# A change to a kernel

A Trainium2 kernel in raw Bass. Each change is traced through the code before it is run; then its result is given, and at the end why.

## The inputs

From the reference program:

~~~python
D_MODEL = 1024
BATCH = 1
SEQ = 512
DEPTH = 2
N_EVEN = (DEPTH + 1) // 2
N_ODD = DEPTH // 2
M_WIDTH = D_MODEL // 2
M_HEADS = 4
M_HEAD_DIM = M_WIDTH // M_HEADS
M_CONV = 4
QKV_BLOCK = 4
M_CHUNK = 64
S_WIDTH = D_MODEL // 2
S_GROUP = 16
S_GROUPS = S_WIDTH // S_GROUP
S_STATE = 64
DT_MIN = 1e-3
DT_MAX = 1e-1
IN_EVEN = 2 * M_WIDTH + S_WIDTH
MIX_EVEN = M_WIDTH + S_WIDTH
H_EXPAND = 128
H_HEADS = D_MODEL // H_EXPAND
H_WIDTH = H_HEADS * H_EXPAND
H_CHUNK = 64
IN_ODD = 4 * H_WIDTH
D_FF = -(-8 * D_MODEL // (3 * 256)) * 256
EPS = 1e-6
GRID_W = 64
CHUNK = 128
Q_BLOCK = 128
N_HEADS = 8
N_KV_HEADS = 2
HEAD_DIM = 64
GQA_GROUP = N_HEADS // N_KV_HEADS
ATTN_WIDTH = N_HEADS * HEAD_DIM
KV_WIDTH = N_KV_HEADS * HEAD_DIM
SG_HEADS = 8
SG_HEAD_DIM = 64
SG_WIDTH = SG_HEADS * SG_HEAD_DIM
MIX_WIDTH = ATTN_WIDTH + SG_WIDTH
IN_WIDTH = ATTN_WIDTH + 2 * KV_WIDTH + 2 * SG_WIDTH
D_FF_2 = 2816
CONV_W = 3
ROPE_THETA = 10000.0
_drawn_inputs = setup_inputs
def setup_inputs(seed=0):
    out = dict(first_inputs(seed))
    for name, value in second_inputs(seed + 1).items():
        if name != "x":
            out[name + "_2"] = value
    return out
def setup_inputs(seed=0):
    import zlib
    import numpy as np
    out = dict(_drawn_inputs(seed))
    spreads = {}
    factors = {'ab_conv_b': 3.871,
     'ab_a_re': 8.0,
     'ab_b_glu': 8.0,
     'c_lb_raw': 7.497,
     'q_norm_g_2': 7.096,
     'k_norm_g_2': 7.112,
     'sg_norm_g_2': 6.507,
     'sg_b_2': 3.343,
     'conv_b_2': 5.971}
    for name, (base, spread) in spreads.items():
        noise = np.random.default_rng([zlib.crc32(name.encode()), seed]).standard_normal(out[name].shape)
        drawn = base * np.exp(spread * noise) if base else spread * noise
        out[name] = __import__('jax').numpy.asarray(drawn.astype(out[name].dtype))
    for name, factor in factors.items():
        out[name] = (out[name] * factor).astype(out[name].dtype)
    return out
~~~

## The kernel

This version passes the check below. Parts that the changes do not touch are left out, as marked.

~~~python
from contextlib import ExitStack, contextmanager
import numpy as np
import concourse.bass as bass
from concourse import mybir
F32 = mybir.dt.float32
F32R = mybir.dt.float32r
ALU = mybir.AluOpType
ACT = mybir.ActivationFunctionType
AX = mybir.AxisListType
P = 128
SEQ = 512
D = 1024
KD = D // P
TT = SEQ // P
D_FF = 2816
KF = D_FF // P
EPS = 1e-6
UNITS = 8 * TT
MIX_AT = (4, 6, 8, 10)
SHARE_AT = (12, 20, 28)
LAST_GELU_AT = 4
SCORE_BANKS = ((2, 3, 4), (0, 1, 4))
VALUE_BANKS = ((0, 1), (2, 3))
# ... lines 24 to 30 stand in the diff
GROUP = 3
SLAB_K = 8
DOWN = [8, 8, KF - 16]
M_HEADS = 4
GATE_ROW = 32
GATE_COLS = GATE_ROW + M_HEADS
GATE_SIZE = 2 * GATE_ROW
GLU_BANKS = (0, 1, 2, 0)
SCORE_ORDER = (0, 1, 3, 2)
SCORE_PLACES = ((4, 0), (5, 0), (6, 0), (5, 3 * P))
WEIGHT_AT = (0, 4 * P, 7 * P, 9 * P)
TOP_BANKS = (7, 3, 7, 3)
TURN_BANKS = (3, 3, 4, 5)
PROJ_BANKS = (0, 1, 2, 3, 6, 7, 0, 1)
GROUPS, GW, STATE = 32, 16, 64
STEP = 8
CH = SEQ // STEP
C_HEADS = 8
C_CHUNK = 64
HEAD = 64
TWO_PI = float(2 * np.pi)
PI_HIGH = 6.28125
PI_MID = float(np.float32(2 * np.pi - 6.28125))
PI_LOW = float(2 * np.pi - 6.28125 - np.float64(np.float32(2 * np.pi - 6.28125)))
ROUND = 1.5 * 2.0 ** 23
HUGE = 3.0e38
PI_IN = 3.1415925
ROWS = {}
def plan_rows():
    at = 0
    for name, count in (("norm", 64), ("attn_norm", 16), ("ffn_norm", 16), ("conv_w", 16), ("conv_b", 4),
                        ("mh_gain", 4), ("skip", 4), ("s5_d", 4),
                        ("b_glu", 4), ("lb_raw", 16), ("c_gain", 8), ("attn_gain", 8), ("sg_gain", 8),
                        ("q_norm", 2), ("k_norm", 2), ("sg_norm", 8),
                        ("a_re", 32), ("a_im", 32), ("pad", 8), ("up_conv", 2 * 4 * 2 * KF)):
        ROWS[name] = at
        at += count
    return at
N_ROWS = plan_rows()
GAINS = ROWS["attn_norm"]
ROW_BLOCKS = -(-N_ROWS // P)
def constants():
    k = np.arange(P)
    zid = np.zeros((P, 2 * P), np.float32)
    zid[k, P + k] = 1
    lead = np.concatenate([zid, np.ones((P, P), np.float32)], 1)
# ... lines 77 to 92 left out
    sin = (np.sin(ang) * np.where(upper, 1, -1)[:, None]).astype(np.float32)
    partner = np.where(upper, k - 16, k + 16)
    turn = (k[:, None] == partner[None, :]).astype(np.float32)
    block = (k[:, None] // HEAD == k[None, :] // HEAD).astype(np.float32)
    late = np.concatenate([cos, sin, turn, block], 1)
    return {"lead": lead, "early": np.ascontiguousarray(early), "late": late}
class Count:
    def __init__(self):
        self.seen, self.shift = {}, {}
    def __call__(self, sem, by=1):
        self.seen[sem.name] = self.seen.get(sem.name, 0) + by
        return self.now(sem)
    def now(self, sem):
        value = self.seen.get(sem.name, 0)
        return value if sem.name not in self.shift else self.shift[sem.name] + value
    @contextmanager
    def loop(self, eng, times, per):
        before = dict(self.seen)
# ... lines 111 to 114 left out
        turn = {k: v - before.get(k, 0) for k, v in self.seen.items() if v != before.get(k, 0)}
        want = {sem.name: by for sem, by in per}
        assert turn == want, f"per turn {turn}, not {want}"
        for k, v in want.items():
            self.seen[k] += (times - 1) * v
def program(nc, a):
    ctx = ExitStack()
    with ctx:
# ... lines 123 to 130 left out
        def sem(name):
            return ctx.enter_context(nc.semaphore(name))
# ... lines 133 to 159 left out
        tmp = place("tmp", [P, 4, SEQ])
# ... lines 161 to 198 left out
        s5_flat = tmp[:, 2:4].rearrange("p t n -> p (t n)")
# ... lines 200 to 206 left out
        s5_t = tmp[:, 0:2].rearrange("p t n -> p (t n)").rearrange("p (g c) -> p g c", g=GROUPS)
# ... lines 208 to 211 left out
        s5_w = tmp[:].rearrange("p t (g c) -> p t g c", c=CH)
# ... lines 213 to 216 left out
        xc = tmp
# ... lines 218 to 223 left out
        weights = [m(f"weights{h}", [P, 10 * P], kb) for h, kb in enumerate((0, 24, 64.25, 48.25))]
        num_tok = [m(f"num_tok{h}", [P, TT, P + 1], kb) for h, kb in enumerate((5.25, 29.25, 69.5, 32))]
# ... lines 226 to 231 left out
        gate_terms = tmp[:, 0, 0:12 * 32].rearrange("p (m e g) -> p m e g", m=12, e=4)
# ... lines 233 to 249 left out
        cos, sin = late[:, 0:SEQ], late[:, SEQ:2 * SEQ]
        turn, halves = late[:, 2 * SEQ:2 * SEQ + P], late[:, 2 * SEQ + P:2 * SEQ + 2 * P]
        qa = m("qa", [P, 5, SEQ], 6)
# ... lines 253 to 264 left out
        prob = tmp
# ... lines 266 to 271 left out
        ua_lo = m("ua_lo", [P, 4, SEQ], 8, F32R)
        oa = m("oa", [P, SEQ], 16)
        ua_sum = sq_sum
        oa_sum = m("oa_sum", [P, SEQ], 46)
        part_sq = m("part_sq", [P, SEQ], 54)
        share_all = mixed
        inv_ua = m("inv_ua", [P, SEQ], 48)
        inv_oa = m("inv_oa", [P, SEQ], 50)
        sq_w = m("sq_w", [P, KD, SEQ], 18)
        head_dev = small[:, 64:64 + 40]
        head_scale = small[:, 152:152 + 40]
        gate_dev = small[:, 104:104 + 32]
        top_score = small[:, 136:140]
        shift = small[:, 140:144]
        total = small[:, 192:208]
        share = small[:, 208:224]
        part_dev = small[:, 224:232]
        part_inv = small[:, 232:240]
        bank = [ctx.enter_context(nc.psum_tensor(f"bank{b}", [P, 512], F32)) for b in range(8)]
        us_dram = nc.dram_tensor("us_dram", [4 * P, STEP, CH], F32, kind="Internal").ap()
        ys_dram = nc.dram_tensor("ys_dram", [4 * P, STEP, CH], F32, kind="Internal").ap()
        bank_free = [sem(f"bank{b}_free") for b in range(8)]
        raw_full = [sem(f"raw{s}_full") for s in range(RING)]
        hi_done = sem("hi_done")
        lo_done = sem("lo_done")
        slab_done = sem("slab_done")
        lead_in, early_in, gains_in, rows_in, rows_in_fast = (
            sem(k) for k in ("lead_in", "early_in", "gains_in", "rows_in", "rows_in_fast"))
        x_in = [sem(f"x{t}_in") for t in range(TT)]
        s5_rows_in, s5_b_in, s5_c_in, lstm_in = (sem(k) for k in ("s5_rows_in", "s5_b_in", "s5_c_in", "lstm_in"))
        x_dev_ready, x_hat_ready, x_hat_turned, x_raw_turned, x_ready = (
            sem(k) for k in ("x_dev_ready", "x_hat_ready", "x_hat_turned", "x_raw_turned", "x_ready"))
        s5_rows_turned = sem("s5_rows_turned")
        gains_turned, par_turned, par_ready = sem("gains_turned"), sem("par_turned"), sem("par_ready")
        eps_ready = sem("eps_ready")
        sq_ready, sum_ready, stat_ready, std_ready = (sem(k) for k in ("sq_ready", "sum_ready", "stat_ready", "std_ready"))
        inv_ready, scale_ready, pool_step, pool_part = (sem(k) for k in ("inv_ready", "scale_ready", "pool_step", "pool_part"))
        h_high, h_ready, hid_ready = (sem(k) for k in ("h_high", "h_ready", "hid_ready"))
        act_for_dve, dve_for_act = sem("ffn_scalar_to_vector"), sem("ffn_vector_to_scalar")
        bank_scaled = sem("bank_scaled")
        vector_step = sem("vector_step")
        scalar_step = sem("scalar_step")
        def signals(name):
            return {k: sem(f"{name}_{k}") for k in ("pe_to_vector", "pe_to_scalar", "vector_to_pe",
                                                     "scalar_to_pe", "vector_to_scalar", "scalar_to_vector")}
        prep = {k: sem(f"prep_{k}") for k in ("pe_to_scalar", "vector_to_pe", "scalar_to_pe", "vector_to_scalar", "scalar_to_vector")}
        hgrn = signals("hgrn")
        s5_c_turned, s5_cx_ready, s5_c_ready = (sem(k) for k in ("s5_c_turned", "s5_cx_ready", "s5_c_ready"))
        s5 = {k: sem(f"s5_{k}") for k in ("pe_to_vector", "pe_to_scalar", "vector_to_pe", "scalar_to_pe")}
        qk_squared, qk_in, qk_summed, qk_rooted, qk_inverted, qk_spread, qk_partner, k_turned, q_turned = (
            sem(f"qk_{k}") for k in ("squared", "in", "summed", "rooted", "inverted", "spread", "partner", "k", "q"))
        k_swapped, v_in, v_turned, v_copied = (sem(k) for k in ("k_swapped", "v_in", "v_turned", "v_copied"))
        vv_in, sgw_turned, sgw_copied, vv_turned, vv_copied, vv_summed, vv_rooted, vv_normal, gate_mixed, gated_ready = (
            sem(k) for k in ("vv_in", "sgw_turned", "sgw_copied", "vv_turned", "vv_copied", "vv_summed", "vv_rooted",
                             "vv_normal", "gate_mixed", "gated_ready"))
        score_ready, max_ready, exp_ready, prob_turned, head_done = (
            sem(k) for k in ("score_ready", "max_ready", "exp_ready", "prob_turned", "head_done"))
        last_gelu = sem("last_gelu")
        copied_by_scalar, copied_by_vector = sem("prob_copied_by_scalar"), sem("prob_copied_by_vector")
        q_roped, q_high, share_ready, share_spread = (sem(k) for k in ("q_roped", "q_high", "share_ready", "share_spread"))
        ua_high, ua_split, ua_summed, oa_ready, oa_high, oa_split, oa_squared, oa_summed = (
            sem(k) for k in ("ua_high", "ua_split", "ua_summed", "oa_ready", "oa_high", "oa_split", "oa_squared", "oa_summed"))
        laid_out, conv_done, xc_ready, value_out, gates_out, proj_out, proj_in = (
            sem(f"lstm_{k}") for k in ("laid_out", "conv_done", "xc_ready", "value_out", "gates_out", "proj_out", "proj_in"))
        soft_ready, tops_ready, stab_ready, low_row, column_out, top_out, diag_ready, weight_ready, scored, weighed = (
            sem(f"lstm_{k}") for k in ("soft_ready", "tops_ready", "stab_ready", "low_row", "column_out", "top_out",
                                       "diag_ready", "weight_ready", "scored", "weighed"))
        num_out, num_in, var_ready, dev_ready, head_scaled, head_turned, skip_ready = (
            sem(f"lstm_{k}") for k in ("num_out", "num_in", "var_ready", "dev_ready", "scaled", "turned", "skip_ready"))
        ys_in, gate_ready, mix_in, mix_high = (sem(k) for k in ("ys_in", "gate_ready", "mix_in", "mix_high"))
        us_stored, us_loaded, us_back, ys_stored, ys_loaded = (sem(k) for k in ("us_stored", "us_loaded", "us_back", "ys_stored", "ys_loaded"))
        late_in, us_ready, ys_ready = sem("late_in"), sem("us_ready"), sem("ys_ready")
        out_turned, out_ready, out_copied, out_stored = (sem(f"out_{k}") for k in ("turned", "ready", "copied", "stored"))
        def cols(w):
            return w.rearrange("(k p) n -> p k n", p=P)
        SIZE = {"ab_in": 12, "ab_glu": 4, "ab_out": 8, "ffn1": 44, "ffn2": 24, "c_in": 32, "c_out": 8,
                "s_in": 14, "s_out": 8, "up": 44, "down": 24}
        parts = [["ab_in", "ab_glu", "ab_out"], ["ffn1", "ffn2"], ["c_in", "c_out"], ["ffn1", "ffn2"],
                 ["s_in", "s_out"], ["up", "down"], ["s_in", "s_out"], ["up", "down"]]
        row_dmas = {gains_in: 0, rows_in: 0, rows_in_fast: 0}
        def block_rows(b):
            return ROWS["a_re"] - P if b == 1 else min(P, N_ROWS - b * P)
        N_SLABS = sum(SIZE[s] for part in parts for s in part)
        def col(name, i=0):
            c = ROWS[name] + i
            return par[:, c:c + 1]
        def col_at(name, i):
            return par[:, bass.ds(i + ROWS[name], 1)]
        def load_rows(queue, landed, src, first):
            at = 0
            while at < src.shape[0]:
                r = (first + at) % P
                k = min(P - r, src.shape[0] - at)
                queue.dma_start(rows[r:r + k, (first + at) // P], src[at:at + k]).then_inc(landed, 16)
                row_dmas[landed] += 1
                at += k
        def load_twice(queue, landed, src, first):
            r, b = first % P, first // P
            for h in range(2):
                queue.dma_start(rows[r:r + src.shape[0], b, HEAD * h:HEAD * h + HEAD], src).then_inc(landed, 16)
# ... lines 372 to 374 left out
        def _(sp):
# ... lines 376 to 387 left out
            def stream(times, slabs, turn):
                if times > 1:
                    with n.loop(sp, times, [(lo_done, slabs)]) as i:
                        turn(i)
                    slab[0] += (times - 1) * slabs
                else:
                    turn(0)
            def plain(w, tiles):
                w = cols(w)
                def turn(i):
                    for t in range(RING):
                        load(w[:, :, bass.ds(i * (RING * P) + t * P, P)])
                stream(tiles // RING, RING, turn)
            def pairs(w, v, at):
                w, v = cols(w), cols(v)
                def turn(i):
# ... lines 404 to 406 left out
                stream(KF // 2, RING, turn)
            def deep(w):
                w = cols(w)
                def turn(i):
# ... lines 411 to 413 left out
                stream(2, RING * len(DOWN), turn)
# ... lines 415 to 424 left out
            def s5_inputs():
                b_re, b_im = (a[k][0].rearrange("g n p -> n g p") for k in ("ab_b_re", "ab_b_im"))
                for v, (first, second) in enumerate(((b_re, b_im), (b_im, b_re))):
                    sp.dma_start(s5_b[0:STATE, v], first).then_inc(s5_b_in, 16)
                    sp.dma_start(s5_b[STATE:P, v], second).then_inc(s5_b_in, 16)
            def s5_outputs():
                c_re, c_im = (a[k][0].rearrange("g p n -> (g p) n").rearrange("(b q) n -> q b n", q=P)
                              for k in ("ab_c_re", "ab_c_im"))
                for v, (first, second) in enumerate(((c_re, c_im), (c_im, c_re))):
# ... lines 434 to 449 left out
            def c():
                w = cols(a["c_w_in"][0])
                def turn(h):
                    for v in (0, 1, 3, 2):
                        load(w[:, :, bass.ds(h * P + v * D, P)])
                stream(C_HEADS, RING, turn)
# ... lines 456 to 477 left out
        def _(pool):
# ... lines 479 to 489 left out
            def add_parts(ready, parts, total, summed, squared=None):
                for j, part in enumerate(parts):
# ... lines 492 to 494 left out
                    done = squared or pool_part
                    ins.then_inc(done, 1)
                    n(done)
                    if j:
                        pool.wait_ge(done, n.now(done))
                        last = nc.gpsimd.tensor_tensor(total[:], total[:], part_sq[:], ALU.add)
                        if j == len(parts) - 1:
                            last.then_inc(summed, 1)
                        else:
                            last.then_inc(pool_part, 1)
                            pool.wait_ge(pool_part, n(pool_part))
            pool.wait_ge(raw_full[RING - 1], 16)
            for key, name in (("attn_norm_g_2", "attn_norm"), ("ffn_norm_g_2", "ffn_norm"), ("ab_conv_b", "conv_b"),
                              ("ab_mh_gain", "mh_gain"), ("ab_skip", "skip"), ("ab_d", "s5_d"), ("ab_b_glu", "b_glu"),
                              ("c_lb_raw", "lb_raw"), ("c_g_gain", "c_gain"), ("attn_out_g_2", "attn_gain"),
                              ("sg_out_g_2", "sg_gain")):
                load_rows(pool, rows_in, a[key].rearrange("l (k p) -> (l k) p", p=P), ROWS[name])
            pool.dma_start(early[:], a["early"]).then_inc(early_in, 16)
            for v, key in enumerate(("ab_wq", "ab_wk", "ab_wv")):
                pool.dma_start(lstm_w4[:, v], a[key][0].rearrange("n d e -> (n d) e").rearrange("(t p) e -> p t e", p=P))\
                    .then_inc(lstm_in, 16)
            w_if = a["ab_w_if"][0].rearrange("(m n e) g -> n m (e g)", n=P // 4, e=4)
            for d in range(4):
                pool.dma_start(lstm_wif[d:P:4].rearrange("p m e g -> p m (e g)"), w_if).then_inc(lstm_in, 16)
            for v in range(2):
                pool.dma_start(lstm_bif[GATE_ROW * v:GATE_ROW * v + M_HEADS, v:v + 1],
                               a["ab_b_if"][0, M_HEADS * v:M_HEADS * v + M_HEADS].unsqueeze(1))\
                    .then_inc(lstm_in, 16)
            pool.wait_ge(us_ready, 1)
            pool.dma_start(us_dram.rearrange("(k p) i c -> p k i c", p=P), us[:]).then_inc(us_stored, 16)
            pool.wait_ge(us_stored, 16)
            by_step = us_dram.rearrange("(g p) i c -> i p g c", p=GW)
            for i in range(STEP):
                k = STEP - 1 - i
                pool.dma_start(u_step[GW * k:GW * k + GW], by_step[i]).then_inc(us_loaded, 16)
            pool.wait_ge(ys_ready, 1)
            by_step = ys_dram.rearrange("(g p) j c -> j p g c", p=GW)
            for j in range(STEP):
                pool.dma_start(by_step[j], ys_step[GW * j:GW * j + GW]).then_inc(ys_stored, 16)
            pool.dma_start(us[:], us_dram.rearrange("(k p) i c -> p k i c", p=P)).then_inc(us_back, 16)
            pool.wait_ge(ys_stored, 16 * STEP)
            pool.dma_start(ys[:], ys_dram.rearrange("(k p) j c -> p k (j c)", p=P)).then_inc(ys_loaded, 16)
            for norms in ((sq_mix,), (sq_in, sq_ffn), (sq_in, sq_mix), (sq_in, sq_ffn), (sq_in,)):
                for sq in norms:
                    add_squares(sq)
            for i in range(2):
                if i:
                    add_squares(tmp, 4)
                pool.wait_ge(x_ready, 8 * (5 + 2 * i))
                pool.dma_start(late[:], a["late"]).then_inc(late_in, 16)
                pool.dma_start(sgw[:], a["sg_w_2"][i].rearrange("h p q -> p h q")).then_inc(late_in, 16)
# ... lines 546 to 551 stand in the diff
        @block.tensor
        def _(pe):
            n = Count()
            at = {"slab": 0, "bank": 0}
            def take(b):
                pe.wait_ge(bank_free[b], n(bank_free[b]))
                return bank[b]
            def product(hi, lo, slabs, tiles, last=None, halfway=None, turn_at=KD // 2, each=None):
                for _ in range(tiles):
                    out = take(at["bank"] % RING)
                    kt = 0
                    for many in slabs:
                        s = at["slab"] % RING
                        pe.wait_ge(lo_done, n(lo_done))
                        for k in range(many):
                            if last and kt == sum(slabs) - 1:
                                pe.wait_ge(*last)
                            if halfway and kt == turn_at:
                                halfway()
                            for w, v in ((w_hi, hi), (w_lo, hi), (w_hi, lo)):
                                mm = nc.tensor.matmul(out[:], w[:, s, k], v[:, kt],
                                                      start=(kt == 0 and w is w_hi and v is hi),
                                                      stop=(kt == sum(slabs) - 1 and v is lo))
                            if each and kt < KD - 1:
                                each(kt)
                            kt += 1
                        mm.then_inc(slab_done, 1)
                        if each:
                            each(KD - 1)
                        at["slab"] += 1
                    at["bank"] += 1
            def products(hi, lo, slabs, tiles, last=None):
                times = tiles // RING
                per = [(lo_done, RING * len(slabs))] + [(bank_free[b], 1) for b in range(RING)]
                if times == 1:
                    product(hi, lo, slabs, RING, last)
                    return
                with n.loop(pe, times, per):
                    product(hi, lo, slabs, RING, last)
                at["slab"] += (times - 1) * RING * len(slabs)
                at["bank"] += (times - 1) * RING
            def spin(out, times):
                for _ in range(times):
                    nc.tensor.matmul(out[:, 0:P], ident, ident, start=True, stop=True)
            def open_group(hi, lo, highs=None, spins=0):
                outs = [take((at["bank"] + t) % RING) for t in range(GROUP)]
# ... lines 598 to 615 left out
            def group(hi, lo, order=range(KD), between=None, before=None, highs=None, spins=0):
                part = open_group(hi, lo, highs, spins=spins)
                for j, k in enumerate(order):
# ... lines 619 to 846 left out
            def out_part(tiles, k, first=False, last=False):
                for b in tiles:
# ... lines 849 to 929 left out
                    mm.then_inc(hgrn["pe_to_vector"], 1)
                def update():
                    u = take(7), take(4)
                    pe.wait_ge(hgrn["scalar_to_pe"], n(hgrn["scalar_to_pe"]))
                    for j in range(7):
                        r = C_CHUNK * (j % 2)
                        mm = nc.tensor.matmul(u[j % 2][:, (j // 2) * P:(j // 2 + 1) * P], c_kt[r:r + C_CHUNK, j // 2],
                                              c_it[r:r + C_CHUNK, j // 2], start=True, stop=True)
                    mm.then_inc(hgrn["pe_to_vector"], 1)
                def read():
                    out = take(5)
                    pe.wait_ge(hgrn["vector_to_pe"], n(hgrn["vector_to_pe"], 2))
                    for t in range(TT):
                        nc.tensor.matmul(out[:, t * P:(t + 1) * P], c_it[:, t], c_s[:, t], start=True, stop=False)
                        for j in (2 * t, 2 * t + 1):
                            if j:
                                mm = nc.tensor.matmul(out[:, j * C_CHUNK:(j + 1) * C_CHUNK], c_state[:, j],
                                                      c_e[:, j * C_CHUNK:(j + 1) * C_CHUNK], start=False, stop=(j % 2 == 1))
                    mm.then_inc(hgrn["pe_to_scalar"], 1)
                def square():
                    out = take(6)
                    pe.wait_ge(hgrn["scalar_to_pe"], n(hgrn["scalar_to_pe"]))
                    nc.tensor.matmul(out[:], ones, c_o[:], start=True, stop=True).then_inc(hgrn["pe_to_scalar"], 1)
                enter(sq_in[:, KD - 1], 8)
                per = [(hgrn["scalar_to_pe"], 2), (hgrn["vector_to_pe"], 3), (lo_done, 4)] + [
                    (bank_free[b], 2 if b in (4, 6, 7) else 1) for b in range(8)]
                with n.loop(pe, C_HEADS - 1, per):
                    for step in (weigh, update, read, square):
                        product(h_hi, h_lo, [KD], 1)
                        step()
                at["slab"] += RING * (C_HEADS - 2)
                at["bank"] += RING * (C_HEADS - 2)
                steps = iter((weigh, update, read, square))
                group(mix_hi, mix_lo, between=lambda: next(steps)())
                product(mix_hi, mix_lo, [KD], 1)
                products(mix_hi, mix_lo, [KD], 4)
                sums(sq_mix)
            def gated(i):
                enter(*((tmp[:, (KD - 1) % 4], 0) if i else (sq_in[:, KD - 1], 8)))
                product(h_hi, h_lo, [KD], 3)
                out = take(4)
                pe.wait_ge(qk_squared, n(qk_squared, 5))
                pe.wait_ge(late_in, n(late_in, 16 * 10))
                for t in range(TT):
                    for j in range(5):
                        c = 2 * (5 * t + j)
# ... lines 976 to 986 stand in the diff
                for t in range(TT):
                    for hh in range(2):
                        c = 2 * (5 * t + 4) + hh
# ... lines 990 to 996 stand in the diff
                nc.tensor.matmul(out[:], swap, qa[:, 4], start=True, stop=True).then_inc(k_swapped, 1)
                out = take(5)
                pe.wait_ge(v_in, n(v_in))
                for t in range(TT):
                    mm = nc.tensor.transpose(out[:, t * P:(t + 1) * P], va[:, t * P:(t + 1) * P], ident)
                mm.then_inc(v_turned, 1)
                for v in range(2):
                    out = take(6 + v)
                    for h in range(4):
                        mm = nc.tensor.transpose(out[:, h * P:(h + 1) * P], sgw[:, 4 * v + h], ident)
                    mm.then_inc(sgw_turned, 1)
                product(h_hi, h_lo, [KD], 2)
                pe.wait_ge(vv_in, n(vv_in))
                for t in range(TT):
                    out = take(4 + t)
                    for f in range(4):
                        mm = nc.tensor.transpose(out[:, f * P:(f + 1) * P], vva[:, f, t * P:(t + 1) * P], ident)
                    mm.then_inc(vv_turned, 1)
                product(h_hi, h_lo, [KD], 2)
                def scores(u):
                    h, t = u // TT, u % TT
                    b = SCORE_BANKS[i][u % 3]
                    out = take(b) if u < LOOK else bank[b]
                    for keys in (k_high, k_low):
                        mm = nc.tensor.matmul(out[:], q_parts[:, h, t * P:(t + 1) * P], keys[:, h // 4],
                                              start=(keys is k_high), stop=(keys is k_low))
                    mm.then_inc(score_ready, 1)
                def mix(j):
                    out = take(5)
                    if j == 0:
                        pe.wait_ge(vv_normal, n(vv_normal))
                        pe.wait_ge(sgw_copied, n(sgw_copied))
                    for t in range(TT):
                        for hh in range(2):
                            mm = nc.tensor.matmul(out[HEAD * hh:HEAD * hh + HEAD, t * P:(t + 1) * P],
                                                  vv_tok[:, t, (2 * j + hh) * HEAD:(2 * j + hh + 1) * HEAD],
                                                  sgw_t[:, 2 * j + hh], start=True, stop=True)
                    mm.then_inc(gate_mixed, 1)
                copied = [0]
                def wait_copies(units):
                    for sem_, by_vector in ((copied_by_scalar, False), (copied_by_vector, True)):
                        more = sum((u in BY_VECTOR) == by_vector for u in range(copied[0], units))
                        if more:
                            pe.wait_ge(sem_, n(sem_, more))
                    copied[0] = units
                def values(j, t, keys):
# ... lines 1043 to 1063 left out
                pe.wait_ge(q_turned, n(q_turned))
# ... lines 1065 to 1088 left out
            def merge():
# ... lines 1090 to 1107 left out
                for v, term in enumerate((ua_sum, oa_sum)):
# ... lines 1109 to 1112 left out
                for k in range(4):
# ... lines 1114 to 1118 left out
                    if k == 1:
                        spreads = take(7), take((first + GROUP) % RING)
                        pe.wait_ge(inv_ready, n(inv_ready))
                        for v, out in enumerate(spreads):
# ... lines 1123 to 1153 left out
        def _(act):
# ... lines 1155 to 1277 left out
            def convolved(tiles):
                for k in tiles:
                    act.wait_ge(conv_done, n(conv_done))
                    nc.scalar.activation(xc[:, k], xc[:, k], ACT.Silu).then_inc(xc_ready, 1)
            def values_of(tiles):
                for k in tiles:
# ... lines 1284 to 1312 left out
            def s5_gelu():
                nc.scalar.activation(warm[:], eps[:], ACT.Gelu_apprx_tanh)
                first = n.now(scalar_step)
# ... lines 1316 to 1413 left out
            def ffn(i):
                enter(("norm", 32 * i + 16))
                def body(i):
                    for p in range(2):
                        slab()
                        act.wait_ge(dve_for_act, n(dve_for_act))
                        nc.scalar.activation(tmp[:, p], tmp[:, p], ACT.Silu).then_inc(act_for_dve, 1)
# ... lines 1421 to 1424 left out
            def c():
# ... lines 1426 to 1433 left out
                def turn(gemm, mixer):
# ... lines 1435 to 1448 left out
                    if gemm:
# ... lines 1450 to 1453 left out
                        nc.scalar.activation(tmp[:, 0], c_d[:], ACT.Exp)
                        nc.scalar.activation(tmp[:, 1], c_d[:], ACT.Exp, scale=-1.0).then_inc(hgrn["scalar_to_vector"], 1)
                        slab()
                    if mixer:
                        act.wait_ge(hgrn["pe_to_scalar"], n(hgrn["pe_to_scalar"]))
                        nc.scalar.activation(tmp[:, 2], bank[6][:], ACT.Ln, bias=eps[:, 0:1], scale=1.0 / P).then_inc(scalar_step, 1)
                        act.wait_ge(scalar_step, n(scalar_step))
                        nc.scalar.activation(tmp[:, 2], tmp[:, 2], ACT.Exp, scale=-0.5).then_inc(hgrn["scalar_to_vector"], 1)
                turn(True, False)
                per = [(slab_done, RING), (bank_scaled, 3), (scalar_step, 1), (hgrn["vector_to_scalar"], 2), (hgrn["pe_to_scalar"], 4)] + [
                    (raw_full[s], 16) for s in range(RING)]
                with n.loop(act, C_HEADS - 1, per):
                    turn(True, True)
                at["split"] += RING * (C_HEADS - 2)
                turn(False, True)
                at["bank"] += RING * C_HEADS
                leave(y_mix, sq_mix, 1, 40)
            def gated(i):
                if i == 0:
                    enter(("attn_norm", 0))
                for t in IN_ORDER:
                    if t == IN_ORDER[6]:
                        act.wait_ge(qk_summed, n(qk_summed))
                        nc.scalar.activation(head_dev, bank[4][:, 0:40], ACT.Sqrt, bias=eps[:, 0:1], scale=1.0 / HEAD)\
                            .then_inc(qk_rooted, 1)
# ... lines 1479 to 1484 left out
                    if t < 5:
                        nc.scalar.activation(qk_sq[:, t], bank[b][:], ACT.Square).then_inc(qk_squared, 1)
                        nc.scalar.activation(qa[:, t], bank[b][:], ACT.Copy, scale=col("q_norm" if t < 4 else "k_norm", i))\
                            .then_inc(bank_free[b], 1)
                        if t == 3:
                            act.drain().then_inc(qk_in, 1)
# ... lines 1491 to 1496 left out
                    for j in {11: (0, 1), 12: (2,), 13: (3,)}.get(t, ()):
                        act.wait_ge(q_roped, n(q_roped))
                        for hh in range(2):
                            r = slice(HEAD * hh, HEAD * hh + HEAD)
                            nc.scalar.activation(q_parts[r, 2 * j + hh], qa[r, j], ACT.Copy).then_inc(q_high, 1)
# ... lines 1502 to 1520 left out
                def exps(u):
# ... lines 1522 to 1525 left out
                    at_ = u % (4 * TT)
                    b = SCORE_BANKS[i][u % 3]
                    nc.scalar.activation(prob[:, u % 4], bank[b][:], ACT.Exp, bias=shift[:, u % 4:u % 4 + 1],
                                         scale=head_scale[:, c:c + 1], accum_out=total[:, at_:at_ + 1]).then_inc(exp_ready, 1)
# ... lines 1530 to 1563 left out
            def stay(slabs, gain, sq, ring=KD):
                if slabs > 1:
                    load_root()
                for k in range(KD):
# ... lines 1568 to 1572 left out
                    if k >= ring:
                        act.wait_ge(pool_step, n.now(pool_step) + max(1, k - ring))
# ... lines 1575 to 1577 left out
            def conv_ffn(i):
                first = at["bank"]
                base = i * 8 * KF
                def body(j):
                    for p in range(2):
                        for v in range(2):
# ... lines 1584 to 1586 left out
                            nc.scalar.activation(tmp[:, 2 * p + v], bank[(first + 2 * p + v) % RING][:], ACT.Identity,
# ... lines 1588 to 1590 left out
                        nc.scalar.activation(tmp[:, 2 * p], tmp[:, 2 * p], ACT.Silu).then_inc(act_for_dve, 1)
                turns(KF // 2, RING, body, [(dve_for_act, 2), (bank_scaled, RING)])
                at["bank"] += 2 * KF
                if i == 0:
                    stay(3, ("attn_norm", 8), tmp, 4)
# ... lines 1596 to 1601 left out
            for v, key in enumerate(("ab_a_re", "ab_a_im")):
# ... lines 1603 to 1633 left out
        def _(dve):
# ... lines 1635 to 1656 left out
            def settle(s=vector_step):
                dve.wait_ge(s, n.now(s))
# ... lines 1659 to 1661 left out
            def flag(s):
                dve.drain().then_inc(s, 1)
            def tt(out, x0, x1, op):
                step(nc.vector.tensor_tensor(out, x0, x1, op))
# ... lines 1666 to 1677 left out
            def parts_of_h(srcs, k0):
                for j, src in enumerate(srcs):
                    ts(h_hi[:, k0 + j], src, 1.0, None, ALU.mult, None)
                settle()
                for j, src in enumerate(srcs):
# ... lines 1683 to 1727 left out
            def s5_prepare():
# ... lines 1729 to 1787 left out
                t0 = tmp[:, 0].rearrange("p (g w) -> p g w", g=GROUPS)
                t1 = tmp[:, 1].rearrange("p (g w) -> p g w", g=GROUPS)
# ... lines 1790 to 1802 left out
                for m_ in (1, 2, 4):
                    def last(t):
                        return t[:, m_:m_ + 1].to_broadcast([P, m_, GROUPS])
                    t2 = tmp[:, 0].rearrange("p (k g) -> p k g", g=GROUPS)[:, 0:m_]
                    t3 = tmp[:, 1].rearrange("p (k g) -> p k g", g=GROUPS)[:, 0:m_]
                    a_, b_ = slice(1, m_ + 1), slice(m_ + 1, 2 * m_ + 1)
                    tt(re[:, b_], re[:, a_], last(re), ALU.mult)
                    tt(t2, im[:, a_], last(im), ALU.mult)
                    tt(im[:, b_], re[:, a_], last(im), ALU.mult)
                    tt(t3, im[:, a_], last(re), ALU.mult)
# ... lines 1813 to 1826 left out
                for i, g in enumerate(quarters):
# ... lines 1828 to 1836 left out
                for i, g in enumerate(quarters):
# ... lines 1838 to 1882 left out
            def convolve():
                for tiles in ((0, 1), (2, 3)):
                    for k in tiles:
                        ts(xc[:, k], xm[:, k], col("conv_w", 12 + k), col("conv_b", k), ALU.mult, ALU.add)
                    settle()
                    for j in (1, 2, 3):
                        for k in tiles:
# ... lines 1890 to 1892 left out
                    for k in tiles:
# ... lines 1894 to 2127 left out
            def ffn(i):
                first = at["bank"]
                def body(j, before=None):
                    for p in range(2):
# ... lines 2132 to 2135 left out
                        dve.wait_ge(slab_done, n.now(slab_done))
                        tt(tmp[:, p], bank[g][:], inv_all, ALU.mult)
# ... lines 2138 to 2140 left out
                        dve.wait_ge(slab_done, n.now(slab_done))
                        tt(tmp[:, 2 + p], bank[u][:], inv_all, ALU.mult)
# ... lines 2143 to 2145 left out
                        tt(tmp[:, 2 + p], tmp[:, 2 + p], tmp[:, p], ALU.mult)
                        k = bass.ds(j * 2 + p, 1)
                        settle()
                        ts(hid_hi[:, k], tmp[:, 2 + p:3 + p], 1.0, None, ALU.mult, None)
                        settle()
                        own(nc.vector.tensor_tensor(hid_lo[:, k], tmp[:, 2 + p:3 + p], hid_hi[:, k].bitcast(F32), ALU.subtract),
# ... lines 2152 to 2158 left out
            def c():
# ... lines 2160 to 2165 left out
                def scale_bank(t):
                    dve.wait_ge(slab_done, n.now(slab_done))
                    own(nc.vector.tensor_tensor(bank_of[t][:], bank_of[t][:], inv_all, ALU.mult), bank_scaled)
                def turn(gemm, mixer, before=None):
# ... lines 2170 to 2201 left out
                    if gemm is not None:
# ... lines 2203 to 2222 left out
                        tt(c_d[:], c_q[:], tmp[:, 0], ALU.mult)
                        tt(c_k[:], c_k[:], tmp[:, 1], ALU.mult)
                        n(slab_done)
                        dve.wait_ge(slab_done, n.now(slab_done))
                        tt(c_i[:], bank_of[3][:], inv_all, ALU.mult)
                        flag(hgrn["vector_to_pe"])
                        flag(free[3])
                        split()
                    if mixer is not None:
                        k = bass.ds(mixer, 1)
                        dve.wait_ge(hgrn["scalar_to_vector"], n(hgrn["scalar_to_vector"]))
                        tt(tmp[:, 2], bank[5][:], tmp[:, 2], ALU.mult)
                        flag(bank_free[6])
                        flag(bank_free[5])
                        settle()
                        stt(tmp[:, 3:4], tmp[:, 2:3], col_at("c_gain", mixer), gc[:, k], ALU.mult, ALU.mult)
                        settle()
                        ts(mix_hi[:, k], tmp[:, 3:4], 1.0, None, ALU.mult, None)
                        settle()
                        own(nc.vector.tensor_tensor(mix_lo[:, k], tmp[:, 3:4], mix_hi[:, k].bitcast(F32), ALU.subtract), h_ready)
                        settle(h_ready)
                turn(0, None, late_inverse)
                per = [(slab_done, RING), (hi_done, RING), (bank_scaled, 3), (hgrn["scalar_to_vector"], 6), (hgrn["pe_to_vector"], 2),
                       (vector_step, 21), (h_ready, 1)]
                with n.loop(dve, C_HEADS - 1, per) as i:
                    turn(i + 1, i)
                at["split"] += RING * (C_HEADS - 2)
                turn(None, C_HEADS - 1)
                at["bank"] += RING * C_HEADS
                leave(1)
                add_normal_h(y_mix, ("norm", 48))
            def gated(i):
                lower, upper = slice(0, HEAD), slice(HEAD, P)
                def parts_of_k(src, places):
                    for kv, r in places:
                        ts(k_high[r, kv], src[r], 1.0, None, ALU.mult, None)
                    settle()
                    for kv, r in places:
                        tt(k_low[r, kv], src[r], k_high[r, kv].bitcast(F32), ALU.subtract)
                def low_of_q(j):
                    dve.wait_ge(q_high, n(q_high, 2))
                    for hh, r, other in ((0, lower, upper), (1, upper, lower)):
                        tt(q_parts[other, 2 * j + hh], qa[r, j], q_parts[r, 2 * j + hh].bitcast(F32), ALU.subtract)
                late_inverse()
                scaled_tile()
                for _ in range(5):
                    scaled_tile()
                dve.wait_ge(qk_rooted, n(qk_rooted))
                own(nc.vector.reciprocal(head_dev, head_dev), qk_inverted)
                flag(bank_free[4])
                settle(qk_inverted)
# ... lines 2274 to 2286 stand in the diff
                        tt(qa[:, j], qa[:, j], a_, ALU.add)
                    if j == 1:
                        settle()
                        scaled_tile()
                        dve.wait_ge(qk_spread, n(qk_spread))
                        own(nc.vector.tensor_tensor(qa[:, 4], qa[:, 4], bank[4][:], ALU.mult), k_turned)
                        flag(bank_free[4])
                        settle(k_turned)
                        parts_of_k(qa[:, 4], ((0, lower), (1, upper)))
                    if j == 2:
                        scaled_tile()
                dve.wait_ge(k_swapped, n(k_swapped))
                parts_of_k(bank[4][:], ((1, lower), (0, upper)))
                flag(bank_free[4])
                low_of_q(0)
                low_of_q(1)
                scaled_tile()
                low_of_q(2)
                scaled_tile()
                low_of_q(3)
                flag(q_turned)
                dve.wait_ge(vv_copied, n(vv_copied))
                for t in range(TT):
                    step(nc.vector.tensor_reduce(gate_dev[:, 8 * t:8 * t + 8], prob_t[0][:, t].rearrange("p (h d) -> p h d", h=8),
                                                 AX.X, ALU.add))
                flag(vv_summed)
                scaled_tile()
                scaled_tile()
                dve.wait_ge(vv_rooted, n(vv_rooted))
                settle()
                step(nc.vector.reciprocal(gate_dev, gate_dev))
                settle()
                for t in range(TT):
                    tt(vv_tok[:, t].rearrange("p (h d) -> p h d", h=8), vv_tok[:, t].rearrange("p (h d) -> p h d", h=8),
                       gate_dev[:, 8 * t:8 * t + 8].unsqueeze(2).to_broadcast([P, 8, HEAD]), ALU.mult)
                flag(vv_normal)
                def last_tile():
                    dve.wait_ge(slab_done, n(slab_done))
                    b = at["bank"] % RING
                    own(nc.vector.tensor_tensor(ua[:, 3], bank[b][:], inv_all, ALU.mult), bank_scaled)
                    flag(bank_free[b])
                    at["bank"] += 1
                    split()
                def maxima(u):
                    c = u % 4
                    dve.wait_ge(score_ready, n(score_ready))
# ... lines 2333 to 2399 left out
            def add_merged(gain):
# ... lines 2401 to 2413 left out
                for k in range(KD):
                    b, side = at["bank"] % RING, 4 + k % GROUP
                    t0, t1 = tmp[:, 2 * (k % 2)], tmp[:, 2 * (k % 2) + 1]
# ... lines 2417 to 2450 left out
            def conv_ffn(i):
                first = at["bank"]
                base = i * 8 * KF
                def body(j, before=None):
                    for p in range(2):
                        for v in range(2):
                            b = (first + 2 * p + v) % RING
                            k = j * 2 + (p + v * KF + base)
                            c_ = tmp[:, 2 * p + v]
# ... lines 2460 to 2462 left out
                            dve.wait_ge(slab_done, n.now(slab_done))
# ... lines 2464 to 2479 left out
                        tt(tmp[:, 2 * p + 1], tmp[:, 2 * p], tmp[:, 2 * p + 1], ALU.mult)
                        settle()
                        ts(hid_hi[:, kk], tmp[:, 2 * p + 1:2 * p + 2], 1.0, None, ALU.mult, None)
                        settle()
                        own(nc.vector.tensor_tensor(hid_lo[:, kk], tmp[:, 2 * p + 1:2 * p + 2], hid_hi[:, kk].bitcast(F32),
# ... lines 2485 to 2549 left out
~~~

## The check

Each version is built for the chip and then run in the instruction-level simulator with its race detector on. The run must end, and the outputs must be finite and agree with the reference within bounds. A version can fail by a data race, a semaphore race, a deadlock, NaN or inf, wrong values, a read of memory that it has not written, or a refusal by the build. The simulator fills memory that was never written with NaN and refuses most reads of bytes that still belong to an earlier tile.

## Change 1, to the kernel above

~~~diff
--- before.py
+++ after.py
@@ -24,7 +24,7 @@
 LOOK = 3
 BY_VECTOR = tuple(u for u in range(UNITS) if u % 5 in (1, 3))
 AB_ORDER = (0, 1, 2, 3, 8, 9, 10, 11, 4, 5, 6, 7)
-PARTNERS = ((4, 5), (0, 6), (1, 7), (2, 5), (3, 6))
+PARTNERS = (4, 0, 1, 2, 3)
 IN_ORDER = [4, 5, 0, 1, 2, 3, 10, 11, 12, 13, 6, 7, 8, 9]
 RING = 4
 AHEAD = 4
@@ -546,6 +546,13 @@
                 for h in range(8):
                     pool.dma_start(sgb[HEAD * (h % 2):HEAD * (h % 2) + HEAD, h // 2],
                                    a["sg_b_2"][i, h].partition_broadcast(HEAD)).then_inc(late_in, 16)
+                pool.wait_ge(qk_in, i + 1)
+                for place_, j in enumerate(PARTNERS):
+                    if place_ == 4:
+                        pool.wait_ge(q_roped, 4 * i + 1)
+                    for r in range(4):
+                        to, at_ = (P // 4) * r, (P // 4) * (r ^ 1)
+                        pool.dma_start(tmp[to:to + P // 4, place_ % 4], qa[at_:at_ + P // 4, j]).then_inc(qk_partner, 16)
                 add_parts(gated_ready, [ua[:, j] for j in range(4)], ua_sum, ua_summed)
                 add_parts(oa_ready, [oa[:]] * 4, oa_sum, oa_summed, oa_squared)
                 add_squares(sq_w)
@@ -976,11 +983,6 @@
                         mm = nc.tensor.matmul(out[:, c:c + 2], qk_sq[:, j, t * P:(t + 1) * P], halves[:, 0:P:HEAD],
                                               start=True, stop=True)
                 mm.then_inc(qk_summed, 1)
-                def partners(tiles):
-                    for j, b in tiles:
-                        nc.tensor.matmul(take(b)[:], turn, qa[:, j], start=True, stop=True).then_inc(qk_partner, 1)
-                pe.wait_ge(qk_in, n(qk_in))
-                partners(PARTNERS[:3])
                 product(h_hi, h_lo, [KD], 1)
                 out = take(4)
                 pe.wait_ge(qk_inverted, n(qk_inverted))
@@ -990,7 +992,6 @@
                         mm = nc.tensor.matmul(out[HEAD * hh:HEAD * hh + HEAD, t * P:(t + 1) * P],
                                               head_dev[:, c:c + 1].to_broadcast([P, HEAD]), ident, start=True, stop=True)
                 mm.then_inc(qk_spread, 1)
-                partners(PARTNERS[3:])
                 product(h_hi, h_lo, [KD], 1)
                 out = take(4)
                 pe.wait_ge(k_turned, n(k_turned))
@@ -2274,13 +2275,12 @@
                 ts(head_scale, head_dev, HEAD ** -0.5, None, ALU.mult, None)
                 scaled_tile()
                 dve.wait_ge(late_in, 16 * 10 * (i + 1))
-                for place_, (j, b) in enumerate(PARTNERS):
+                for place_, j in enumerate(PARTNERS):
                     a_ = tmp[:, place_ % 4]
-                    dve.wait_ge(qk_partner, n(qk_partner))
-                    tt(a_, bank[b][:], sin, ALU.mult)
+                    dve.wait_ge(qk_partner, n(qk_partner, 16 * 4))
+                    tt(a_, a_, sin, ALU.mult)
                     tt(qa[:, j], qa[:, j], cos, ALU.mult)
                     settle()
-                    flag(bank_free[b])
                     if j < 4:
                         own(nc.vector.tensor_tensor(qa[:, j], qa[:, j], a_, ALU.add), q_roped)
                     else:
~~~

### Trace

1. Hunks in order.
 - `PARTNERS` becomes `(4, 0, 1, 2, 3)`, tile numbers only. Banks 5, 6, 7, 5, 6 leave the tuple.
 - Pool: waits on `qk_in`, and on `q_roped` for place 4. It issues 20 DMAs per `i` from `qa[at_:at_+32, j]` to `tmp[to:to+32, place_ % 4]`, each adding 16 to `qk_partner`.
 - PE: `partners`, its `qk_in` wait and the first three matmuls with `turn` go.
 - PE: the last two such matmuls go.
 - Vector: waits `qk_partner` by 64 per tile, multiplies `a_` by `sin` in place, and no longer flags `bank_free[b]`.

2. Bank accounting. Each removed matmul contained one `take(b)`, so the takes lost are bank 5 twice, bank 6 twice and bank 7 once. The removed `flag(bank_free[b])` ran for the same five entries. Takes and releases therefore fall equally. The next printed take of bank 5, `out = take(5)` before the `va` transposes, now consumes the release of whoever held bank 5 before the partners. Balanced; no hang arises here from the printed lines.

3. Waits that went with the PE block. `pe.wait_ge(qk_in, n(qk_in))` protected the PE's reads of `qa[:, j]`, and those reads are gone. The PE's next printed `qa` read is `swap` with `qa[:, 4]`, under `pe.wait_ge(k_turned, ...)`. The `head_dev` read has its own `qk_inverted` wait. Nothing printed is left bare on the PE.

4. Does Pool read finished `qa`? Scalar order is tiles 4, 0, 1, 2, 3 among `t < 5`. `if t == 3: act.drain().then_inc(qk_in, 1)` follows the last of them, and the drain waits for the engine to go idle. For i=0 Pool waits for 1, for i=1 it waits for 2, matching one increment per `gated` call. All five `qa` tiles are written before any DMA reads them.

5. Can Pool and Vector block each other? Pool places 0 to 3 need only `qk_in`. Vector place 0 (j=4) needs 64, place 1 (j=0) needs 128, and both come from DMAs issued without `q_roped`. Place 1 then executes `own(..., q_roped)`, giving 1 for i=0. Place 4 waits `4 * i + 1` = 1, so it is released. For i=1 the count starts at 4 from four query tiles, and the wait is 5. No cycle.

6. Reuse of `tmp[:, 0]` at place 4. Vector's last read of it at place 0 is `tt(qa[:, j], qa[:, j], a_, ALU.add)` with j=4, earlier on the strict FIFO queue than the j=0 add that raises `q_roped`. Between them stands the `settle()` of place 1, which waits for the vector steps already counted. The overwrite at place 4 is ordered by that wait.

7. Are earlier users of `tmp` finished when the first DMA writes? For i=1, Pool itself ran `add_squares(tmp, 4)`, and the PE's `enter(tmp[:, 3], ...)` precedes its products. Vector applies `inv_all` in `scaled_tile`, and Scalar's `qa` writes come from scaled banks, so `qk_in` appears to follow the sums. Parts of that chain are in lines left out, so nothing is claimed from it.

8. Operand legality. The copies are SBUF to SBUF, issued from GpSimd, 32 partitions in dim 0, 512 elements in a row. No PSUM is touched by the DMAs. Vector's `tt(a_, a_, sin, ALU.mult)` reads SBUF operands at partition 0, element-wise in place. The dtype of `qa` and `tmp` is the default of their allocators, and GpSimd can cast in any case. No refusal shows.

9. What does each `qk_partner` wait prove? For i=0 Pool issues places 0 to 3 with no wait between them: 16 DMAs, 256 increments, all on one semaphore. Vector waits at 64, 128, 192, 256, then 320. The Trainium skill's page "DMA: Bandwidth & Descriptors" says each SDMA engine posts its own increment, that DMAs are not ordered against each other, and that two in flight on one semaphore can fill each other's count. At the wait for 64, place 0 can contribute, for example, 60 while place 1 contributes 4. Vector would then read `tmp[:, 0]` with missing rows. It also would run `tt(qa[:, 4], qa[:, 4], cos, ALU.mult)` while a place 0 DMA still reads `qa[:, 4]`.

10. Does any line close that? A middle trip: the wait for 192 covers places 0, 1 and 2, while place 3 was already issued and can supply up to 64 of it. The wait for 256 is exact, because place 4 is gated by `q_roped`. The wait for 320 is exact too. For i=1 the waits 384, 448 and 512 have the same ambiguity; 576 and 640 are totals. So three waits per call can be met by different increments. Compare `late_in`: its waits of 160 and 320 are totals (1 + 1 + 8 DMAs per `i`), and the ring has one `raw_full` per slot. The `qk_in` wait precedes all 16 and orders none of them.

11. Is the permutation the old one? `turn` puts row `partner[m]` into output row m, and `partner = np.where(upper, k - 16, k + 16)`: distance 16 whatever `upper` is. The DMA uses `to = 32r`, `at_ = 32(r ^ 1)`: row 0 receives row 32, row 40 receives row 8. That is distance 32. `sin` and `cos` are unchanged, so the rotation mixes the wrong components on every row. Queries and keys would be wrong, finite, and visible in the comparison, since the q and k norm gains are scaled up by about 7.

12. Ranking. Two faults stand. The wrong partner rows are certain in value, but show only when the outputs are compared. The ambiguous `qk_partner` waits are a structural property of the code on every schedule, and lie in the run itself, under the detector, before any comparison. The overlap of DMA reads with Vector's `qa` writes is a consequence of the same waits. The forecast is a semaphore race on `qk_partner`, first at Vector's wait for 64; wrong values would be what remains if the detector let it through.

Verdict before the run: it fails with a semaphore race (chance of passing: 2 in 100).

### Result

The version failed with a semaphore race.

~~~text
SemaphoreRace: DVE (I-12062) waits for semaphore $178 qk_partner >= 64, which can be met by Pool (I-1267) (incremented it to 16), Pool (I-1268) (incremented it to 32), Pool (I-1269) (incremented it to 48), Pool (I-1270) (incremented it to 64) and also by Pool (I-1279) (incremented it to 208), Pool (I-1280) (incremented it to 224), Pool (I-1281) (incremented it to 240), Pool (I-1282) (incremented it to 256): on hardware the wait may pass after either.
~~~

## Trying a fix

Step 9 found this: `qk_partner` >= 64 is met by I-1267 to I-1270 or helped by I-1279 to I-1282. Pool must wait out each place's copies before issuing the next, needing no new semaphore. Step 11's wrong partner rows need 16-row blocks, hence eight copies, 128 counts per place.

~~~diff
--- before.py
+++ after.py
@@ -551,7 +551,8 @@
                     if place_ == 4:
                         pool.wait_ge(q_roped, 4 * i + 1)
-                    for r in range(4):
-                        to, at_ = (P // 4) * r, (P // 4) * (r ^ 1)
-                        pool.dma_start(tmp[to:to + P // 4, place_ % 4], qa[at_:at_ + P // 4, j]).then_inc(qk_partner, 16)
+                    for r in range(8):
+                        to, at_ = (P // 8) * r, (P // 8) * (r ^ 1)
+                        pool.dma_start(tmp[to:to + P // 8, place_ % 4], qa[at_:at_ + P // 8, j]).then_inc(qk_partner, 16)
+                    pool.wait_ge(qk_partner, 16 * 8 * (5 * i + place_ + 1))
                 add_parts(gated_ready, [ua[:, j] for j in range(4)], ua_sum, ua_summed)
                 add_parts(oa_ready, [oa[:]] * 4, oa_sum, oa_summed, oa_squared)
@@ -2278,5 +2279,5 @@
                 for place_, j in enumerate(PARTNERS):
                     a_ = tmp[:, place_ % 4]
-                    dve.wait_ge(qk_partner, n(qk_partner, 16 * 4))
+                    dve.wait_ge(qk_partner, n(qk_partner, 16 * 8))
                     tt(a_, a_, sin, ALU.mult)
                     tt(qa[:, j], qa[:, j], cos, ALU.mult)
~~~

Every later increment is now issued after Pool has seen the full count that Vector waits for, so each wait has one meaning. The totals are 640 per call on both engines, and place 4 still needs only the `q_roped` of place 1, so no cycle forms. Blocks of 16 rows match `turn`, provided `upper` marks the odd blocks, as is likely. The remaining risk is an earlier reader of `tmp` in left-out lines when Pool's copies begin. Chance of passing: 83 in 100.

The patched version passed the check.

The run confirms that waiting out each place's copies removes the race and that 16-row blocks give values within bounds; the patched version was not run on a chip.

The patch cures the fault but gives up overlap between places. Its wait after place 4 orders more than needed: the next call starts behind `qk_in`, which Scalar raises only after it has waited for the fourth `q_roped` of this call, and Vector raises that one after its own wait for place 4.

- "Pool must wait out each place's copies": one semaphore per place would also do, if that many are free.
- "place 4 still needs only the `q_roped` of place 1": it now also needs Pool's wait after place 3.
- The parity of `upper` and the absence of an earlier reader of `tmp` rested on left-out lines; only the pass in the simulator bears them out.

## Why change 1 failed

The message names the deciding fault: the wait for 64 can be met by place 0's increments and also by place 3's, which are ordered neither after that wait nor after the increments that it counts. The Trainium skill's page "DMA: Bandwidth & Descriptors" warns of the same for DMAs in flight on one semaphore. Before the change each partner tile was one PE matmul with one increment, and matmuls complete in program order.

A second fault stood behind the first: a copy that replaces `turn` has to keep its row distance, 16.

A chip could be harmed too: that page reports stale partitions from such sharing, so `tmp` could be multiplied by `sin` before its rows land (not run).

The trace in hindsight. The forecast before the first run was right, and step 9 decided it.

Step 10 is false at "The wait for 256 is exact, because place 4 is gated by `q_roped`". Place 1 raises `q_roped` after the wait for 128, so place 4 may be in flight at the waits for 192 and 256. Hence "three waits per call" should be four, and "576 and 640 are totals" holds for 640 alone.

Step 7 rested on left-out lines, and step 8 guessed the dtypes. The message settles neither of those two points.

Step 11's second fault is absent from the patched version, which uses `P // 8`. Its effect alone was not run.

To carry over. When a matmul with one increment is replaced by several DMAs on a shared semaphore, check for each partial threshold which later DMAs may already be in flight, including those released by a gate that opens before the wait. Check separately that the block size of the copy gives the old permutation distance.
